# A change to a kernel

A Trainium2 kernel in raw Bass. Each change is traced through the code before it is run; then its result is given, and at the end why.

## The inputs

From the reference program:

~~~python
D_MODEL = 1024
BATCH = 1
SEQ = 128
DEPTH = 2
DEC_BATCH = 1
DEC_SEQ = 256
PAST_LEN = 128
GRID_W = 64
N_EVEN = (DEPTH + 1) // 2
N_ODD = DEPTH // 2
CHUNK = 128
Q_BLOCK = 128
RET_HEADS = 4
RET_DK = 128
RET_DV = 128
ML_HEADS = 4
ML_DK = 128
ML_DV = 128
GQA_HEADS = 8
GQA_KV_HEADS = 2
GQA_HD = 64
DIFF_HEADS = 4
DIFF_DH = 64
ROPE_THETA = 10000.0
PEER_HEADS = 8
N_KEYS = 128
N_EXPERTS = N_KEYS * N_KEYS
PK_DIM = 256
PK_TOPK = 16
PEER_BLOCK = 128
N_MOD = 6
ALPHA = (2 * DEPTH) ** 0.25
BETA = (8 * DEPTH) ** -0.25
LN_EPS = 1e-5
RMS_EPS = 1e-6
EVEN_WIDTHS = (RET_HEADS * RET_DK, RET_HEADS * RET_DK, RET_HEADS * RET_DV, RET_HEADS * RET_DV,
               ML_HEADS * ML_DK, ML_HEADS * ML_DK, ML_HEADS * ML_DV, ML_HEADS * ML_DV, 4 * ML_HEADS)
EVEN_IN = sum(EVEN_WIDTHS)
EVEN_MIX = RET_HEADS * RET_DV + ML_HEADS * ML_DV
ODD_IN = sum(ODD_WIDTHS)
ODD_MIX = GQA_HEADS * GQA_HD + DIFF_HEADS * 2 * DIFF_DH
~~~

The reference program's inputs, by name, type and shape:

~~~text
x_prompt: float32 [1, 128, 1024]
x_sample: float32 [1, 256, 1024]
state_ret: float32 [1, 1, 2, 4, 128, 128]
state_mlstm_C: float32 [1, 1, 2, 4, 128, 128]
state_mlstm_n: float32 [1, 1, 2, 4, 128]
state_mlstm_m: float32 [1, 1, 2, 4]
cache_gqa_k: float32 [1, 1, 128, 2, 64]
cache_gqa_v: float32 [1, 1, 128, 2, 64]
cache_diff_k: float32 [1, 1, 128, 4, 2, 64]
cache_diff_v: float32 [1, 1, 128, 4, 128]
c: float32 [1, 1024]
c_ctx: float32 [1024]
ada_w: float32 [2, 1024, 6144]
ada_b: float32 [2, 6144]
ln_g: float32 [2, 2, 1024]
ln_b: float32 [2, 2, 1024]
even_w_in: float32 [1, 1024, 4112]
even_b_gate: float32 [1, 16]
ret_decay_logit: float32 [1, 2, 4]
ret_gn_g: float32 [1, 512]
ml_gn_g: float32 [1, 512]
even_w_out: float32 [1, 1024, 1024]
odd_w_in: float32 [1, 1024, 2304]
q_norm_g: float32 [1, 64]
k_norm_g: float32 [1, 64]
diff_lambda: float32 [1, 4, 64]
diff_subln_g: float32 [1, 128]
odd_w_out: float32 [1, 1024, 1024]
peer_w_q: float32 [2, 1024, 2048]
peer_sub_keys: float32 [2, 2, 128, 128]
peer_u: float32 [2, 16384, 1024]
peer_v: float32 [2, 16384, 1024]
~~~

## The kernel

This version passes the check below. Parts that the changes do not touch are left out, as marked.

~~~python
from contextlib import ExitStack
import math
import numpy as np
import concourse.bass as bass
from concourse import mybir
from concourse.alu_op_type import AluOpType as ALU
F32 = mybir.dt.float32
F32R = mybir.dt.float32r
BF16 = mybir.dt.bfloat16
F16 = mybir.dt.float16
U32 = mybir.dt.uint32
ACT = mybir.ActivationFunctionType
AX = mybir.AxisListType.X
P = 128
D = 1024
KB = D // P
# ... lines 17 to 19 left out
N_MOD = 6
H = 4
HW = H * P
# ... lines 23 to 27 left out
CH = 512
EVEN_CH = 256
JC = 4
ADA_CH = N_MOD * D // CH
# ... lines 32 to 41 left out
C_IDENT, C_IOTA, C_KEEPF, C_KEEPB, C_RELF, C_RELB = (P * n for n in range(6))
# ... lines 43 to 49 left out
        self.eng, self.sem, self.n = eng, sem, 0
# ... lines 51 to 58 left out
def build(nc, I, O):
# ... lines 60 to 69 left out
    def sb(st, name, shape, dt=F32):
        return st.enter_context(nc.sbuf_tensor(unique(name), shape, dt))
    def ps(st, name, shape, dt=F32):
        return st.enter_context(nc.psum_tensor(unique(name), shape, dt))
    def sem(st, name):
        s = nc.alloc_semaphore(unique(name))
        taken_sems.append(s)
        return s
    with top:
        X = sb(top, "X", [P, TT, D])
        CST = sb(top, "CST", [P, C_ALL])
# ... lines 81 to 87 left out
        ROOM = -(-nc.sbuf_base // 32) * 32
        WD = nc.dram_tensor("spread_gates", [P, TD // TG, N_KEYS, TG], F32).ap()
        GROW = [nc.dram_tensor(f"gate_row{n}", [1, 2 * D], F32).ap() for n in range(2 * DEPTH)]
        ident = CST[:, C_IDENT:C_IDENT + P]
        iota = CST[:, C_IOTA:C_IOTA + P]
        FIRST = 2 * ADA_CH // N_MOD * 2
        HALF_COLS = CH // 2
        def ada_half(l, m):
            n, hf = divmod(m, 2)
# ... lines 97 to 103 left out
        def cond_slot(k, q):
            return CTZ[:, k, 6 - 2 * q:14 - 2 * q]
        def part_columns(pe, PM, ROW, PICK, row, part, turned):
            to = PM[:, part * 16:part * 16 + 16].rearrange("p (q c j) -> p c q j", q=4, c=2)
            for c in range(2):
                mm = pe.matmul(to[:, c], ROW[:, row, c * P:(c + 1) * P], PICK[:, 0:8], start=True, stop=True)
            mm.then_inc(turned, 1)
        def mod_add(dve, v, l, PM, a, b):
            c = slice(a * KB, b * KB)
            v.seq(dve.tensor_tensor(MOD[:, l, c, :], PM[:, 2 * a * KB:2 * b * KB].rearrange("p (c j) -> p c j", j=2),
                                    B[:, (l * N_MOD + a) * KB:(l * N_MOD + b) * KB].unsqueeze(2).broadcast_to([P, (b - a) * KB, 2]), ALU.add))
            for part in (1, 4):
                if a <= part < b:
                    m = MOD[:, l, part * KB:(part + 1) * KB, :]
                    v.seq(dve.tensor_scalar_add(m, m, 1.0))
# ... lines 119 to 129 left out
        def even_project(first_ada, HT, HH, HL, W, w_in, QKT, RV, RG, MVA, MO, LI, FF, RT, rows, KR, MHR, MLR):
# ... lines 131 to 135 left out
            with ExitStack() as st:
                SLOTS, PARTS, NCH = len(w_in), 2, 8 * HW // EVEN_CH
# ... lines 138 to 144 left out
                EX = sb(st, "decay_exp", [P, 2 * H, P])
# ... lines 146 to 148 left out
                AW = sb(st, "ada_w_ring", [P, 2, KB, HALF_COLS])
# ... lines 150 to 153 left out
                ROW = sb(st, "mod_rows", [P, 2, HALF_COLS])
                PICK = sb(st, "mod_pick", [P, 32])
# ... lines 156 to 159 left out
                SU = EX[:, :, :].rearrange("p (d h) e -> p d h e", d=2)
# ... lines 161 to 172 left out
                PR = ps(st, "mod_row_ps", [P, 2, CH])
                PM = ps(st, "mod_ps", [P, N_MOD * KB * 2])
# ... lines 175 to 180 left out
                aw_in = [sem(st, f"ada_w_in{n}") for n in range(2)]
# ... lines 182 to 192 left out
                aw_used, row_ready, turned, rows_zero, pick_made, gate_mod, gate_stored, gate_landed = (
                    sem(st, n) for n in ("ada_w_used", "row_ready", "turned", "rows_zero", "pick_made", "gate_mod", "gate_row_stored",
                                         "gate_rows_landed"))
# ... lines 196 to 205 left out
                def _(sp):
# ... lines 207 to 217 left out
                    for n in range(NCH):
                        if n >= 2:
                            sp.wait_ge(aw_used, n - 1)
                        sp.dma_start(AW[:, n % 2], ada_half(0, FIRST + n)).then_inc(aw_in[n % 2], 16)
                        if n + SLOTS < NCH:
                            sp.wait_ge(w_lo, n + 1)
                            sp.dma_start(W[:, n % SLOTS], I["even_w"][n + SLOTS]).then_inc(w_in[n % SLOTS], 16)
# ... lines 225 to 257 left out
                def _(pe):
# ... lines 259 to 265 left out
                    pe.wait_ge(rows_zero, 2)
# ... lines 267 to 294 left out
                    def ret_begin(h):
                        if h:
                            pe.wait_ge(o_taken, h)
# ... lines 298 to 333 left out
                    pe.wait_ge(pick_made, 1)
# ... lines 335 to 357 left out
                    for n in range(NCH):
# ... lines 359 to 377 left out
                        pe.wait_ge(aw_in[n % 2], 16 * (n // 2 + 1))
# ... lines 379 to 381 left out
                        if q == 0 and g:
                            pe.wait_ge(row_ready, g)
# ... lines 384 to 387 left out
                        mm.then_inc(aw_used, 1)
                        if g and q == 0:
                            pe.wait_ge(row_ready, g)
# ... lines 391 to 410 left out
                    pe.wait_ge(row_ready, REST // 4)
                    part_columns(pe, PM, ROW, PICK, (REST // 4 - 1) % 2, N_MOD - 1, turned)
                @block.scalar
                def _(act):
                    def high_part(n):
                        act.wait_ge(w_in[n % SLOTS], 16 * (n // SLOTS + 1))
                        if n >= PARTS:
                            act.wait_ge(item_done, items(n - PARTS + 1))
                        act.activation(WH[:, n % PARTS], W[:, n % SLOTS], ACT.Copy).then_inc(w_hi, 1)
# ... lines 420 to 436 left out
                    def ret_rows(h):
                        act.wait_ge(o_done, h + 1)
                        act.activation(QKT[:, h, :], PJ[:, 2, 0:T], ACT.Copy).then_inc(o_taken, 1)
# ... lines 440 to 442 left out
                    def first_rows(i):
# ... lines 444 to 446 left out
                        act.activation(ROW[:, i % 2, :], PR[:, i % 2, 0:HALF_COLS], ACT.Copy).then_inc(first_row, 1)
# ... lines 448 to 471 left out
                    for n in range(NCH):
                        for i in range(items(n + 1) - items(n)):
# ... lines 474 to 481 left out
                            src, at = row_bank(item), slice(half * EVEN_CH, (half + 1) * EVEN_CH)
                            heads = slice(half * PER, (half + 1) * PER)
                            if what == 0:
                                act.activation(RV[:, t, heads, :], src.rearrange("p (h e) -> p h e", h=PER), ACT.Copy).then_inc(item_taken, 1)
                            elif what == 1:
                                g = half * TT + t
                                act.activation(RG[:, t, at], src, ACT.Copy).then_inc(rg_in, 1)
                                if g >= 2:
                                    act.wait_ge(sig_done, g - 1)
                                act.activation(SG[:, g % 2, :], src, ACT.Sigmoid).then_inc(item_taken, 1)
                            elif what == 2:
                                act.activation(MVA[:, t, heads, 0:P], src.rearrange("p (h e) -> p h e", h=PER), ACT.Copy).then_inc(item_taken, 1)
                            else:
                                act.activation(MO[:, t, at], src, ACT.Sigmoid).then_inc(item_taken, 1)
# ... lines 496 to 507 left out
                        if n % 4 == 3:
                            g = n // 4
                            act.wait_ge(aw_used, n + 1)
                            if g >= 2:
                                act.wait_ge(turned, g - 1)
                            act.activation(ROW[:, g % 2, :], PR[:, 0, 0:HALF_COLS], ACT.Copy).then_inc(row_ready, 1)
# ... lines 514 to 540 left out
                def _(dve):
                    def low_part(n):
                        dve.wait_ge(w_hi, n + 1)
                        dve.tensor_tensor(WL[:, n % PARTS], W[:, n % SLOTS], WH[:, n % PARTS].bitcast(F32), ALU.subtract).then_inc(w_lo, 1)
# ... lines 545 to 555 left out
                    def run_maxima():
# ... lines 557 to 568 left out
                        dve.tensor_tensor(NM[:, :], BB[:, :], MM[:, :], ALU.add).then_inc(m_ready, 1)
# ... lines 570 to 588 left out
                    def head_stats(h):
                        dve.wait_ge(o_taken, h + 1)
# ... lines 591 to 628 left out
                    for n in range(2):
                        dve.memset(PR[:, n, :], 0.0).then_inc(rows_zero, 1)
# ... lines 631 to 638 left out
                    dve.tensor_reduce(PICK[:, :], ident.rearrange("p (j c) -> p c j", j=4), AX, ALU.add).then_inc(pick_made, 1)
# ... lines 640 to 730 left out
        def fold_tile(act, PO, HT, t, turned, taken, halves=1):
# ... lines 732 to 755 left out
        def norm_half(dve, v, f, t, half, S, stay=False):
# ... lines 757 to 770 left out
        def restore_x(pool, LN, row_in, step, done):
            pool.wait_ge(row_in, 32)
            for t in range(TT):
                pool.tensor_tensor(X[:, t, :], X[:, t, :], LN[:, 0, :], ALU.mult).then_inc(step, 1)
                pool.wait_ge(step, t + 1)
                pool.tensor_tensor(X[:, t, :], X[:, t, :], LN[:, 1, :], ALU.add).then_inc(done, 1)
# ... lines 777 to 819 left out
        def tail_dve(dve, v, PF, HT, HH, HL, S, root_in, root_out, scaled, x_turned, x_taken, half_taken, h_hi_rest, h_lo):
# ... lines 821 to 823 left out
            dve.tensor_scalar(x, x, S[2][:, 2, 2:3], S[2][:, 2, 3:4], ALU.mult, ALU.add).then_inc(scaled, 1)
# ... lines 825 to 846 left out
        def out_project_even(MIX, MH, MHR, MLR, WHA, WHB, W, w_at, l, HH, HL, ahead, behind, follow):
            WQ, wq_in, WQH, U, u_in, UH, PH_, PQ = follow
            with ExitStack() as st:
# ... lines 850 to 869 left out
                PIECES = [(n, k) for half in (0, 4) for n in range(2) for k in (half, half + 2)]
# ... lines 871 to 880 left out
                def _(pe):
# ... lines 882 to 888 left out
                    def products(t, n, k):
                        if t == 0 and k % 2 == 0:
                            pe.wait_ge(w_lo, PIECES.index((n, k)) + 1)
# ... lines 892 to 897 left out
                    def first_products():
                        to = slice(0, P)
                        for part, (m, w) in enumerate(((MHR[:, :, to], WH[0, 0]), (MLR[:, 0], WH[0, 0]), (MHR[:, :, to], WL[:, 0]))):
                            for k in range(H):
                                if part == 2 and k % 2 == 0:
                                    pe.wait_ge(w_lo, PIECES.index((0, k)) + 1)
# ... lines 904 to 1031 left out
        def out_project_split(MIX, MH, W, w_at, w_in, l, HH, HL, ahead, behind, follow):
            WQ, wq_in, WQH, U, u_in, UH, PH_, PQ = follow
            with ExitStack() as st:
# ... lines 1035 to 1051 left out
                PIECES = 2 * KB // 2
# ... lines 1053 to 1201 left out
        class Map:
            def __init__(self, base, size):
                self.base, self.size = base, size
            def at(self, name, offset, shape, dt=F32):
# ... lines 1206 to 1211 stand in the diff
        IN_TURN = [2 if h % 6 == 2 else 1 for h in range(GATE_N)]
        assert SEL_N + sum(TAIL_N) + sum(IN_TURN) + LAST_N == EARLY
        def hidden_products(pe, PH_, UH, UL, HH, HL, n, uh, ul, g_done, h_done):
# ... lines 1215 to 1224 left out
        def peer_front(l, M, shared, rows, ada):
            (HH, HL, U, UH, UL, HG, V0, W0, PH_, HD, u_in, uh, ul, h_done, g_done, w0_in, WQ, KEY, wq_in, key_in, hg_out, WQH, PQ) = shared
            PICK0, IDIG, IDXV, IDXG, ACT0 = rows
            with ExitStack() as st:
# ... lines 1229 to 1268 left out
                w_out = [sem(st, f"w_stored{n}") for n in range(2)]
                early = ExitStack()
# ... lines 1271 to 1277 stand in the diff
                    PM = ps(early, "mod_ps", [P, N_MOD * KB * 2])
                    aw_in = [sem(st, f"ada_w_in{n}") for n in range(SLOTS)]
                    aw_used, row_done, row_ready, mod_turned, rows_zero, pick_made, mod_made = (sem(st, n) for n in (
                        "ada_w_used", "row_done", "row_ready", "mod_turned", "rows_zero", "pick_made", "mod_made"))
                early.close()
                PT = ps(st, "pick_ps", [P, CH])
# ... lines 1284 to 1290 stand in the diff
                    return I["ada_w"][ada * ADA_CH + n][:, 4 * kg:4 * kg + 4, 256 * hf:256 * hf + 256]
                @block.sync
                def _(sp):
# ... lines 1294 to 1305 left out
                    if ada is not None:
                        for m in range(SLOTS):
                            sp.dma_start(AW[:, m], ada_piece(m)).then_inc(aw_in[m], 16)
                    gates_at = SEL_N + sum(TAIL_N)
                    for n in range(EARLY):
# ... lines 1311 to 1316 left out
                        if ada is not None and n < SEL_N:
                            for m in range(3 * n + SLOTS, min(3 * n + SLOTS + 3, PIECES)):
                                sp.wait_ge(aw_used, m - SLOTS + 1)
                                sp.dma_start(AW[:, m % SLOTS], ada_piece(m)).then_inc(aw_in[m % SLOTS], 16)
# ... lines 1321 to 1332 left out
                def _(pool):
                    restore_x(pool, LN, ln_in, x_step, x_back)
                    if ada is not None:
                        pool.wait_ge(aw_used, PIECES)
# ... lines 1337 to 1339 left out
                def _(pe):
# ... lines 1341 to 1363 left out
                    def mod_piece(m):
                        half, kg = divmod(m, 2)
                        pe.wait_ge(aw_in[m % SLOTS], 16 * (m // SLOTS + 1))
                        g, q = divmod(half, 4)
                        if kg == 0 and q == 0 and g >= 2:
                            pe.wait_ge(row_ready, g - 1)
                        for i in range(4):
                            mm = pe.matmul(PR[32 * i:32 * i + 8, g % 2, 0:256], cond_slot(4 * kg + i, q), AW[:, m % SLOTS, i, :],
# ... lines 1372 to 1378 stand in the diff
                        part_columns(pe, PM, ROW, PICK, g % 2, g, mod_turned)
                    def hidden(n):
                        if n < 2:
# ... lines 1382 to 1386 left out
                    def picks(t):
# ... lines 1388 to 1390 left out
                        for kind in range(3):
                            mm = pe.transpose(PT[:, kind * P:(kind + 1) * P], GS[:, t, kind, :], ident)
# ... lines 1393 to 1404 left out
                    for b in range(SEL_N):
                        query(b)
                        if ada is not None:
                            if b == 0:
                                pe.wait_ge(rows_zero, 2)
                                pe.wait_ge(pick_made, 1)
# ... lines 1411 to 1415 left out
                        if ada is not None:
                            for g in range(parts_by(b - 2) if b >= 2 else 0, parts_by(b - 1) if b else 0):
                                mod_turn(g)
                        if b >= 2 or ada is None:
# ... lines 1420 to 1426 stand in the diff
                        for _ in range(few):
                            hidden(n)
                            n += 1
                        if t < TT:
                            if t == 0:
                                pe.wait_ge(s_taken, SEL_N)
                            if t == 0 and ada is not None:
# ... lines 1434 to 1443 left out
                    assert n == EARLY + 1
                @block.scalar
                def _(act):
# ... lines 1447 to 1472 left out
                    def mod_row(g):
                        act.wait_ge(aw_used, 8 * g + 8)
                        if g >= 2:
                            act.wait_ge(mod_turned, g - 1)
                        act.activation(ROW[:, g % 2, :], PR[:, g % 2, 0:256], ACT.Copy).then_inc(row_ready, 1)
# ... lines 1478 to 1527 left out
                def _(dve):
# ... lines 1529 to 1645 left out
                    if ada is not None:
                        for n in range(2):
                            dve.memset(PR[:, n, :], 0.0).then_inc(rows_zero, 1)
                        dve.tensor_reduce(PICK[:, :], ident.rearrange("p (j c) -> p c j", j=4), AX, ALU.add).then_inc(pick_made, 1)
# ... lines 1650 to 1652 left out
                    for b in range(SEL_N):
                        low_part(b + 1)
                        if b + 2 < SEL_N:
# ... lines 1656 to 1660 left out
                    n = SEL_N + 1
                    low_part(n)
                    select_keys(SEL_N - 1)
# ... lines 1664 to 1668 left out
                    low_part(n + 3)
                    v.seq(dve.tensor_copy(IB[:, :, :, :], IX[:, :, :, :]))
                    digit_pairs()
# ... lines 1672 to 1679 stand in the diff
                    low_part(n + 4)
                    v.mark(dve.tensor_copy(IOB[:, :], iota))
                    n += 5
# ... lines 1683 to 1714 left out
        def peer_experts(l, M, shared, rows, out, behind, follow):
            (HH, HL, U, UH, UL, HG, V0, W0, PH_, HD, u_in, uh, ul, h_done, g_done, w0_in, WQ, KEY, wq_in, key_in, hg_out, WQH, PQ) = shared
            PICK0, IDIG, IDXV, IDXG, ACT0 = rows
            with ExitStack() as st:
# ... lines 1719 to 1735 left out
                if out is None:
                    NHH, NHL, OW, ow_in, OWH, OWL, Z = follow
                    ow_hi, ow_lo, h_hi, h_ready, first_done, first_taken = (sem(st, n) for n in (
                        "odd_w_hi_ready", "odd_w_lo_ready", "next_h_hi", "next_h_ready", "first_odd_done", "first_odd_taken"))
                V, W = (V0, V1), (W0, W1)
                PO = ps(st, "out_ps", [P, TT, 2, CH])
# ... lines 1742 to 1823 left out
                def _(pe):
                    def outs(o, t, columns=(0, 1)):
# ... lines 1826 to 1854 left out
                    for o in range(LATE, N_KEYS):
                        pe.wait_ge(a_done, o + 1)
                        pe.wait_ge(vl, o + 1)
                        outs(o, 1, (0,)).then_inc(f_half, 1)
                        outs(o, 1, (1,)).then_inc(f_done, 1)
# ... lines 1860 to 1878 left out
                def _(act):
# ... lines 1880 to 1908 left out
                    if out is None:
# ... lines 1910 to 1922 left out
                        for t in range(2):
                            act.wait_ge(first_done, t + 1)
                            act.activation(Z[:, t, 0:OW[0].shape[-1]], PH_[:, t, 0:OW[0].shape[-1]], ACT.Copy).then_inc(first_taken, 1)
# ... lines 1926 to 1932 left out
                def _(pool):
# ... lines 1934 to 1982 left out
                    if out is not None:
                        pool.wait_ge(row_in, 32)
                        for t in range(TT - 1):
# ... lines 1986 to 1989 left out
                            pool.tensor_tensor(x, x, LN[:, 1, :], ALU.add).then_inc(x_ready, 1)
# ... lines 1991 to 1998 left out
                def _(dve):
# ... lines 2000 to 2081 left out
                    else:
                        x, t = X[:, TT - 1, :], TT - 1
                        dve.wait_ge(row_in, 32)
                        for half in range(2):
# ... lines 2086 to 2088 left out
                            dve.scalar_tensor_tensor(x[:, c], f, S[2][:, t, 2:3], LN[:, 1, c], ALU.mult, ALU.add).then_inc(x_last, 1)
# ... lines 2090 to 2132 left out
        def odd_project(HH, HL, W, w_in, WH, WL, Z, GS, LN, ctx):
            with ExitStack() as st:
                SLOTS, PARTS, NW = len(w_in), 2, W[0].shape[-1]
                NCH = Z.shape[-1] // NW
# ... lines 2137 to 2153 left out
                def _(sp):
                    sp.dma_start(LN[:, 0, :], spread(I["ln_g"][0, 1:2, :], D)).then_inc(ln_in, 16)
                    sp.dma_start(LN[:, 1, :], spread(I["ln_b"][0, 1:2, :], D)).then_inc(ln_in, 16)
                    for n in range(READY_LOW + SLOTS, NCH):
                        sp.wait_ge(w_lo, 2 * (n - SLOTS - READY_LOW) + 2)
                        sp.dma_start(W[n % SLOTS], I["odd_w"][n]).then_inc(w_in[n % SLOTS], 16)
# ... lines 2160 to 2169 left out
                    sp.dma_start(O["new_gk"], Z[:, 0, 512:640]).then_inc(out_st, 16)
                    sp.dma_start(O["new_dk"], Z[:, 0, 1152:1664]).then_inc(out_st, 16)
                    sp.dma_start(O["new_gv"], Z[:, 0, 1664:1792]).then_inc(out_st, 16)
                    sp.dma_start(O["new_dv"], Z[:, 0, 1792:2304]).then_inc(out_st, 16)
# ... lines 2174 to 2199 left out
                def _(act):
                    def high_part(n):
                        act.wait_ge(w_in[n % SLOTS], 16 * (n // SLOTS + 1))
                        act.wait_ge(done, TT * (n - PARTS + 1) - TAKEN)
                        for a in range(0, KB, 4):
                            act.activation(WH[n % PARTS][:, a:a + 4], W[n % SLOTS][:, a:a + 4], ACT.Copy).then_inc(w_hi, 1)
                    act.dma_start(QG[:, :], spread(I["qk_norm_g"], 2 * HD)).then_inc(g_in, 16)
                    for n in range(NCH):
                        if READY <= n + 1 < NCH:
                            high_part(n + 1)
                        for t in range(TT):
# ... lines 2211 to 2214 left out
                            act.activation(Z[:, t, n * NW:(n + 1) * NW], PJ[:, item % 4, 0:NW], ACT.Copy).then_inc(taken, 1)
# ... lines 2216 to 2219 left out
                def _(dve):
# ... lines 2221 to 2226 left out
                    def mean_squares():
# ... lines 2228 to 2232 left out
                        dve.tensor_scalar(MS[:, :, :], MS[:, :, :], 1.0 / HD, RMS_EPS, ALU.mult, ALU.add).then_inc(root_in, 1)
# ... lines 2234 to 2243 left out
                    def rotate():
                        dve.wait_ge(taken, TT * ROPE_CH - TAKEN)
                        for t in range(TT):
                            if t:
# ... lines 2248 to 2256 left out
                                v.mark(dve.tensor_tensor(x[:, :, :, 1, :], r[2], r[3], ALU.add))
                                v.wait()
                            for g in range(2):
                                ins = dve.tensor_copy(GS[:, t, g * HD:(g + 1) * HD], Z[:, t, 512 + (1 - g) * HD:512 + (2 - g) * HD])
# ... lines 2261 to 2267 left out
                    for n in range(NCH):
                        if READY <= n + 1 < NCH:
                            low_part(n + 1)
                        if n == QK_CH:
                            mean_squares()
# ... lines 2273 to 2279 stand in the diff
                CK, CV, LB, SG, c_in, l_in = ctx
                E = sb(st, "exp_s", [P, 2, 2, 3 * P])
                ET = sb(st, "exp_t", [P, 2, 2, 3 * P])
                MX = sb(st, "row_max", [P, 2, 2, 2])
                SB = 4
                SU = sb(st, "row_sum", [P, SB, 2, 2])
# ... lines 2286 to 2292 left out
                PO = ps(st, "o_ps", [P, 2, CH])
                (squared, root_set, v_step, turned, turn_taken, turn_taken_v, l_sum, l_exp, s_done, m_ready, e_done, t_done, t_taken, o_done, o_taken,
# ... lines 2295 to 2300 stand in the diff
                def width(n):
# ... lines 2302 to 2307 stand in the diff
                         + [(KT[:, 1, :], [GS[:, t, :] for t in range(TT)] + [CK[:, 1, :]])]
                         + [(KT[:, 2 + b, :], [Z[:, t, 1152 + b * P:1152 + (b + 1) * P] for t in range(TT)] + [CK[:, 2 + b, :]])
                            for b in range(4)])
                def banks(n):
# ... lines 2312 to 2318 stand in the diff
                        if n >= 4:
                            pe.wait_ge((turn_taken, turn_taken_v)[n % 2], (n - 4) // 2 + 1)
                        if n == 8:
                            pe.wait_ge(c_in, 96)
                        for k, x in enumerate(src):
                            mm = pe.transpose(banks(n)[:, k * P:(k + 1) * P], x, ident)
# ... lines 2325 to 2327 left out
                    def scores(n):
                        t, units = GROUPS[n]
# ... lines 2330 to 2338 left out
                        mm.then_inc(s_done, 1)
                    def weighted(n):
                        t, units = GROUPS[n]
# ... lines 2342 to 2348 stand in the diff
                                for i in range(blocks):
                                    off = (u // 2) * HD if u < 4 else P + (u - 4) * P
# ... lines 2351 to 2363 stand in the diff
                        for c in range(2):
                            for i in range(used(n) // P):
                                mm = pe.transpose(PT[:, c, i * P:(i + 1) * P], E[:, n % 2, c, i * P:(i + 1) * P], ident)
# ... lines 2367 to 2369 left out
                    weighted(len(GROUPS) - 1)
                @block.scalar
                def _(act):
                    act.wait_ge(l_sum, 1)
                    act.activation(NL[:, 0:2], NL[:, 0:2], ACT.Exp).then_inc(l_exp, 1)
                    for n, (dst, src) in enumerate(TURNS):
                        if n % 2 == 0:
                            act.wait_ge(turned, n + 1)
                            act.activation(dst, banks(n)[:, 0:len(src) * P], ACT.Copy).then_inc(turn_taken, 1)
                    def exps(n):
# ... lines 2380 to 2382 left out
                        if n >= SB:
                            act.wait_ge(o_taken, n - SB + 1)
                        for m in range(len(GROUPS[n][1])):
                            at = slice(m * width(n), (m + 1) * width(n))
                            for c in range(2):
                                ins = act.activation(E[:, n % 2, c, at], PS[:, n % 2, c, at], ACT.Exp, scale=HD ** -0.5,
                                                     bias=MX[:, n % 2, c, m:m + 1], accum_out=SU[:, n % SB, c, m:m + 1])
                        ins.then_inc(e_done, 1)
                    def square(n):
                        t, units = GROUPS[n]
                        for u in units:
                            if u >= 4:
                                act.wait_ge(o_taken, n + 1)
                                act.activation(SQ[:, u - 4, :], MIX[:, t, u, :], ACT.Square, accum_out=MS[:, t, u - 4:u - 3]).then_inc(squared, 1)
# ... lines 2397 to 2400 left out
                    for n in range(len(GROUPS)):
                        if n + 1 < len(GROUPS):
                            exps(n + 1)
                        act.wait_ge(t_done, n + 1)
# ... lines 2405 to 2410 stand in the diff
                            for first in range(TT - 1):
                                roots(first)
                    act.wait_ge(root_set, 1)
                    act.activation(ROOT[:, :], ROOT[:, :], ACT.Sqrt)
                    for n in range(len(GROUPS) - 3, len(GROUPS)):
# ... lines 2416 to 2418 left out
                def _(dve):
                    v = Steps(dve, v_step)
                    dve.wait_ge(l_in, 32)
                    l = LB[:, :].rearrange("p (a b e) -> p a b e", a=2, b=2)
                    v.seq(dve.tensor_tensor(TMP[:, 0, :].rearrange("p (a e) -> p a e", a=2), l[:, :, 0, :], l[:, :, 1, :], ALU.mult))
# ... lines 2424 to 2429 stand in the diff
                            dve.tensor_copy(dst, banks(n)[:, 0:len(src) * P]).then_inc(turn_taken_v, 1)
                    def maxes(n):
                        many = len(GROUPS[n][1])
# ... lines 2433 to 2435 left out
                        mx = MX[:, n % 2, :, 0:many]
                        v.seq(dve.tensor_reduce(mx, PS[:, n % 2, :, 0:used(n)].rearrange("p c (m k) -> p c m k", m=many), AX, ALU.max))
                        dve.tensor_scalar_mul(mx, mx, -HD ** -0.5).then_inc(m_ready, 1)
# ... lines 2439 to 2451 stand in the diff
                                ins = dve.tensor_scalar(MIX[:, t, u, HD:P], outs[m][:, P:P + HD], su[:, 1, m:m + 1], None, ALU.mult)
                                if m + 1 < many:
                                    v.mark(ins)
                        else:
                            for m in range(many):
                                v.mark(dve.tensor_scalar(TMP[:, (n + m) % 2, :], outs[m][:, P:2 * P], su[:, 1, m:m + 1], None, ALU.mult))
                            v.wait()
                            for m, u in enumerate(units):
                                ins = dve.scalar_tensor_tensor(MIX[:, t, u, :], outs[m][:, 0:P], su[:, 0, m:m + 1], TMP[:, (n + m) % 2, :],
                                                               ALU.mult, ALU.add)
                                if m + 1 < many:
                                    v.mark(ins)
                        ins.then_inc(o_taken, 1)
                    def head_roots(t):
                        dve.wait_ge(squared, H * (t + 1))
                        dve.tensor_scalar(MS[:, t, :], MS[:, t, :], 1.0 / P, RMS_EPS, ALU.mult, ALU.add).then_inc(root_in, 1)
                    def head_gains(t):
                        dve.wait_ge(root_out, t + 1)
                        v.seq(dve.reciprocal(MS[:, t, :], MS[:, t, :]))
                        for h in range(H):
                            m = MIX[:, t, 4 + h, :]
# ... lines 2473 to 2475 left out
                    for n in range(1, len(GROUPS)):
                        maxes(n)
                        if n == 1:
                            dve.wait_ge(l_exp, 1)
                            v.seq(dve.tensor_tensor(NL[:, 2:3], NL[:, 1:2], NL[:, 0:1], ALU.subtract))
# ... lines 2481 to 2492 stand in the diff
                    dve.wait_ge(scaled, TT * H)
        def mlstm(QKT, MVA, MO, MIX, rows, ahead, W, w_in, WH):
            NM, MM, COL, MC, WIN, WOLD = (rows[n] for n in ("m_rows", "run_max", "cols", "m_cols", "w_in", "w_old"))
            with ExitStack() as st:
# ... lines 2497 to 2628 left out
                def _(pool):
# ... lines 2630 to 2633 left out
                    for n in range(N):
                        t, h = divmod(n, H)
                        pool.wait_ge(num_taken, n + 1)
                        pool.tensor_tensor(MIX[:, t, h, :], HB[:, n % 4, :], MO[:, t, h * P:(h + 1) * P], ALU.mult).then_inc(mixed, 1)
                    pool.wait_ge(mixed, N)
                @block.vector
                def _(dve):
# ... lines 2641 to 2698 left out
                    for n in range(N):
# ... lines 2700 to 2704 left out
                        dve.scalar_tensor_tensor(HB[:, n % 4, :], PN[n % 4][:, 256:256 + P], DEN[:, n % 4, 1:2], HB[:, n % 4, :],
                                                 ALU.mult, ALU.add).then_inc(num_taken, 1)
                    dve.wait_ge(num_taken, N)
        with ExitStack() as ev:
# ... lines 2709 to 2740 left out
            with ExitStack() as pr:
                SLOTS = 2
                HH = sb(pr, "h_hi", [P, KB, T], F32R)
                HL = sb(pr, "h_lo", [P, KB, T], F32R)
                W = sb(pr, "even_w_ring", [P, SLOTS, KB, EVEN_CH])
                w_in = [sem(pr, f"even_w_in{n}") for n in range(SLOTS)]
                even_project(first_ada, HT, HH, HL, W, w_in, QKT, RV, RG, MVA, MO, LI, FF, RT, rows, KR, MHR, MLR)
            MIX = sb(ev, "mix", [P, TT, H, P])
            wo_at = -(-nc.sbuf_base // 32) * 32
            WO = sb(ev, "w_out", [P, 2, KB, CH])
            wo_in = sem(ev, "w_out_in")
            mlstm(QKT, MVA, MO, MIX, rows, [(WO[:, n], I["even_w_out"][n], wo_in) for n in range(2)], WO, wo_in, WHA)
            renew_semaphores(wo_in)
# ... lines 2754 to 2757 left out
        OW = [nc.alloc_sbuf_tensor_at(unique("odd_w_slot"), [P, KB, 384], F32, offset=ROOM + o)[:, :, :] for o in (77824, 93696)]
# ... lines 2759 to 2761 left out
        OWH, OWL = ([nc.alloc_sbuf_tensor_at(unique(n), [P, KB, 384], F32R, offset=ROOM + ODD_SPLIT + o + 24576 * i)[:, :, :] for i in range(2)]
                    for n, o in (("odd_w_hi", 0), ("odd_w_lo", 12288)))
        Z = nc.alloc_sbuf_tensor_at(unique("odd_rows"), [P, TT, 2304], F32, offset=ROOM + 36864)[:, :, :]
        peer(0, bufs, None, [(OW[n], I["odd_w"][n], ow_in[n]) for n in range(2)], (*next_h, OW, ow_in, OWH, OWL, Z))
        with ExitStack() as od:
# ... lines 2767 to 2769 left out
            END = nc.sbuf_usable_end // 32 * 32 - 7168
            ctx = tuple(nc.alloc_sbuf_tensor_at(unique(n), shape, F32, offset=END + o)[(slice(None),) * len(shape)] for n, shape, o in (
                ("ctx_k", [P, 6, P], 0), ("ctx_v", [P, 5 * P], 3072), ("lambda_rows", [P, 4 * HD], 5632), ("subln_gain", [P, P], 6656)))
            ctx += tuple(sem(od, n) for n in ("cache_in", "lambda_in"))
            assert nc.sbuf_base == ROOM + 36864
            sb(od, "odd_rows_room", [P, TT, 2304])
            GS = sb(od, "gk_swapped", [P, TT, P])
            MIX = sb(od, "mix", [P, TT, 2 * H, P])
            with ExitStack() as pr:
                slab = sb(pr, "odd_w_room", [P, (93696 + 12288 - 78336) // 4])
                LN = nc.alloc_sbuf_tensor_at(unique("ln_rows"), [P, 2, D], F32, offset=ROOM + 66048)[:, :, :]
                odd_project(HH, HL, OW, ow_in, OWH, OWL, Z, GS, LN, ctx)
            renew_semaphores(*ctx[4:])
# ... lines 2783 to 2789 stand in the diff
                              (WQ, wq_in, WQH, U, u_in, UH, PH_, PQ))
        peer(1, bufs, O["y"])
# ... lines 2792 to 2809 left out
        at = pos[t * P:(t + 1) * P]
# ... lines 2811 to 2870 left out
    I = {n: nc.dram_tensor(f"in_{n}", v.shape, mybir.dt.from_np(v.dtype), kind="ExternalInput").ap()
         for n, v in arrays.items()}
# ... lines 2873 to 2881 left out
~~~

## The check

Each version is built for the chip and then run in the instruction-level simulator with its race detector on. The run must end, and the outputs must be finite and agree with the reference within bounds. A version can fail by a data race, a semaphore race, a deadlock, NaN or inf, wrong values, a read of memory that it has not written, or a refusal by the build. The simulator fills memory that was never written with NaN and refuses most reads of bytes that still belong to an earlier tile.

## Change 1, to the kernel above

~~~diff
--- before.py
+++ after.py
@@ -1206,6 +1206,7 @@
                 n = math.prod(shape[1:]) * (2 if dt in (BF16, F16) else 4)
                 assert offset % 32 == 0 and offset + n <= self.size, (name, offset, n, self.size)
                 return nc.alloc_sbuf_tensor_at(unique(name), shape, dt, offset=self.base + offset)[(slice(None),) * len(shape)]
+        ADA_FRONT, ADA_PARTS = 3, 8
         EARLY = 64
         SEL_N = 2 * PH
         TAIL_N, GATE_N, LAST_N = (11, 4, 4, 4), TD // 16, 6
@@ -1271,7 +1272,7 @@
                 ps(early, "q_room", [P, 2, CH])
                 PS = ps(early, "score_ps", [P, CH])
                 if ada is not None:
-                    PIECES, SLOTS = 4 * ADA_CH, 4
+                    PIECES, SLOTS = ADA_FRONT * ADA_PARTS, 4
                     AW = M.at("ada_w_ring", M.v0, [P, SLOTS, 4, 256])
                     ROW, PICK = take["mod_rows"], take["mod_pick"]
                     PR = ps(early, "mod_row_ps", [P, 2, CH])
@@ -1284,7 +1285,7 @@
                 PW = ps(st, "spread_ps", [P, 4, CH])
                 block = st.enter_context(nc.Block())
                 def parts_by(b):
-                    return min(3 * b + 3, 4 * ADA_CH) // 8
+                    return min(3 * b + 3, ADA_FRONT * ADA_PARTS) // ADA_PARTS
                 def ada_piece(m):
                     half, kg = divmod(m, 2)
                     n, hf = divmod(half, 2)
@@ -1372,7 +1373,7 @@
                                            start=(kg == 0 and q == 0), stop=(kg == 1 and q == 3))
                         mm.then_inc(aw_used, 1)
                     def mod_pieces(b):
-                        for m in range(3 * b, 3 * b + 3):
+                        for m in range(3 * b, min(3 * b + 3, PIECES)):
                             mod_piece(m)
                     def mod_turn(g):
                         pe.wait_ge(row_ready, g + 1)
@@ -1420,7 +1421,7 @@
                             hidden(b)
                     scores(SEL_N - 1)
                     if ada is not None:
-                        for g in range(parts_by(SEL_N - 2), N_MOD):
+                        for g in range(parts_by(SEL_N - 2), ADA_FRONT):
                             mod_turn(g)
                     n = SEL_N
                     for t, few in enumerate(TAIL_N):
@@ -1672,8 +1673,8 @@
                     low_part(n + 4)
                     n += 2
                     if ada is not None:
-                        dve.wait_ge(mod_turned, N_MOD)
-                        mod_add(dve, v, ada, PM, 0, N_MOD)
+                        dve.wait_ge(mod_turned, ADA_FRONT)
+                        mod_add(dve, v, ada, PM, 0, ADA_FRONT)
                         dve.sem_inc(mod_made, 1)
                     low_part(n + 3)
                     softmax_out()
@@ -2273,7 +2274,7 @@
                         if n == QK_CH + 1:
                             norms()
                     rotate()
-        def attend(Z, GS, MIX, ctx, ahead):
+        def attend(Z, GS, MIX, ctx, ahead, ada):
             with ExitStack() as st:
                 QT = sb(st, "q_t", [P, 8, T])
                 KT = sb(st, "k_t", [P, 6, 4 * P])
@@ -2295,6 +2296,14 @@
                  root_in, root_out, scaled) = (
                     sem(st, n) for n in ("squared", "root_set", "v_step", "turned", "turn_taken", "turn_taken_v", "l_sum", "l_exp", "s_done",
                                          "m_ready", "e_done", "t_done", "t_taken", "o_done", "o_taken", "root_in", "root_out", "scaled"))
+                AW_SLOTS = 4
+                AW = sb(st, "ada_w_ring", [P, AW_SLOTS, 4, 256])
+                ROW = sb(st, "mod_rows", [P, 1, 256])
+                PICK = sb(st, "mod_pick", [P, 32])
+                PR, PM = PO[:, 1, 0:256], PO[:, 1, 256:256 + N_MOD * KB * 2]
+                aw_in = [sem(st, f"ada_w_in{n}") for n in range(AW_SLOTS)]
+                aw_used, row_ready, mod_turned, rows_zero, pick_made = (sem(st, n) for n in (
+                    "ada_w_used", "row_ready", "mod_turned", "rows_zero", "pick_made"))
                 block = st.enter_context(nc.Block())
                 GROUPS = [(0, (u, u + 1)) for u in range(0, 8, 2)] + [(t, (u,)) for t in (1, 2) for u in range(8)]
                 ROOT_AT = 16
@@ -2302,6 +2311,15 @@
                     return P if GROUPS[n][0] == 0 else 3 * P
                 def used(n):
                     return len(GROUPS[n][1]) * width(n)
+                def output(n):
+                    return PO[:, n % 2, :] if n < PROMPT else PO[:, 0, n % 2 * 256:n % 2 * 256 + 256]
+                PROMPT, MOD_AT, MOD_EACH = 4, 6, 4
+                PIECES = (N_MOD - ADA_FRONT) * ADA_PARTS
+                assert PIECES == 2 * MOD_EACH * (N_MOD - ADA_FRONT) and MOD_AT + PIECES // 2 < len(GROUPS)
+                def ada_piece(m):
+                    half, kg = divmod(ADA_FRONT * ADA_PARTS + m, 2)
+                    n, hf = divmod(half, 2)
+                    return I["ada_w"][ada * ADA_CH + n][:, 4 * kg:4 * kg + 4, 256 * hf:256 * hf + 256]
                 TURNS = ([(QT[:, b, :], [Z[:, t, b * P:(b + 1) * P] for t in range(TT)]) for b in range(4)]
                          + [(QT[:, 4 + b, :], [Z[:, t, 640 + b * P:640 + (b + 1) * P] for t in range(TT)]) for b in range(4)]
                          + [(KT[:, 0, :], [Z[:, t, 512:640] for t in range(TT)] + [CK[:, 0, :]])]
@@ -2312,7 +2330,12 @@
                     return PS[:, n // 2 % 2, n % 2, :]
                 @block.sync
                 def _(sp):
+                    for m in range(AW_SLOTS):
+                        sp.dma_start(AW[:, m], ada_piece(m)).then_inc(aw_in[m], 16)
                     load_ahead(sp, ahead)
+                    for m in range(AW_SLOTS, PIECES):
+                        sp.wait_ge(aw_used, m - AW_SLOTS + 1)
+                        sp.dma_start(AW[:, m % AW_SLOTS], ada_piece(m)).then_inc(aw_in[m % AW_SLOTS], 16)
                 @block.tensor
                 def _(pe):
                     for n, (dst, src) in enumerate(TURNS):
@@ -2342,7 +2365,7 @@
                         blocks = width(n) // P
                         pe.wait_ge(t_taken, n + 1)
                         if n >= 2:
-                            pe.wait_ge(o_taken, n - 1)
+                            pe.wait_ge(o_taken, n if n == PROMPT + 1 else n - 1)
                         for m, u in enumerate(units):
                             for c in range(2):
                                 w = HD if u < 4 else P
@@ -2351,13 +2374,34 @@
                                     src = Z[:, 0, 1664 + off:1664 + off + w] if t == 0 else (
                                         Z[:, 1 + i, 1664 + off:1664 + off + w] if i < 2 else CV[:, off:off + w])
                                     at = (2 * m + c) * P
-                                    mm = pe.matmul(PO[:, n % 2, at:at + w], ET[:, n % 2, c, (m + i) * P:(m + i + 1) * P], src,
+                                    mm = pe.matmul(output(n)[:, at:at + w], ET[:, n % 2, c, (m + i) * P:(m + i + 1) * P], src,
                                                    start=(i == 0), stop=(i == blocks - 1))
                         mm.then_inc(o_done, 1)
+                    def mod_piece(m):
+                        half, kg = divmod(m, 2)
+                        q = half % 4
+                        pe.wait_ge(aw_in[m % AW_SLOTS], 16 * (m // AW_SLOTS + 1))
+                        for i in range(4):
+                            mm = pe.matmul(PR[32 * i:32 * i + 8, :], cond_slot(4 * kg + i, q), AW[:, m % AW_SLOTS, i, :],
+                                           start=(kg == 0 and q == 0), stop=(kg == 1 and q == 3))
+                        mm.then_inc(aw_used, 1)
+                    def modulation(n):
+                        g, r = divmod(n - MOD_AT, MOD_EACH)
+                        if n < MOD_AT or n > MOD_AT + PIECES // 2:
+                            return
+                        if n == MOD_AT:
+                            pe.wait_ge(rows_zero, 1)
+                            pe.wait_ge(pick_made, 1)
+                        if r == 0 and g:
+                            pe.wait_ge(row_ready, g)
+                            part_columns(pe, PM, ROW, PICK, 0, ADA_FRONT + g - 1, mod_turned)
+                        for m in range(2 * (n - MOD_AT), min(2 * (n - MOD_AT) + 2, PIECES)):
+                            mod_piece(m)
                     scores(0)
                     for n in range(len(GROUPS)):
                         if n + 1 < len(GROUPS):
                             scores(n + 1)
+                        modulation(n)
                         pe.wait_ge(e_done, n + 1)
                         if n >= 1:
                             pe.wait_ge(t_taken, n)
@@ -2405,6 +2449,12 @@
                         if n >= 2:
                             act.wait_ge(o_done, n - 1)
                         act.activation(ET[:, n % 2, :, 0:used(n)], PT[:, :, 0:used(n)], ACT.Copy).then_inc(t_taken, 1)
+                        g, r = divmod(n - MOD_AT, MOD_EACH)
+                        if r == MOD_EACH - 1 and 0 <= g < N_MOD - ADA_FRONT:
+                            act.wait_ge(aw_used, ADA_PARTS * (g + 1))
+                            if g:
+                                act.wait_ge(mod_turned, g)
+                            act.activation(ROW[:, 0, :], PR, ACT.Copy).then_inc(row_ready, 1)
                         if n >= 3:
                             square(n - 3)
                         if n == ROOT_AT:
@@ -2424,6 +2474,7 @@
                     dve.tensor_reduce(NL[:, 0:2], TMP[:, 0, :].rearrange("p (a e) -> p a e", a=2), AX, ALU.add).then_inc(l_sum, 1)
                     v.seq(dve.tensor_scalar_mul(SG[:, :], SG[:, :], 1.0 - LAM_INIT))
                     dve.memset(ROOT[:, :], 1.0).then_inc(root_set, 1)
+                    dve.tensor_reduce(PICK[:, :], ident.rearrange("p (j c) -> p c j", j=4), AX, ALU.add).then_inc(pick_made, 1)
                     for n, (dst, src) in enumerate(TURNS):
                         if n % 2:
                             dve.wait_ge(turned, n + 1)
@@ -2439,13 +2490,13 @@
                     def heads(n):
                         t, units = GROUPS[n]
                         many = len(units)
-                        b, su = n % 2, SU[:, n % SB, :, 0:many]
+                        su = SU[:, n % SB, :, 0:many]
                         dve.wait_ge(e_done, n + 1)
                         v.seq(dve.reciprocal(su, su))
                         if units[0] >= 4:
                             v.seq(dve.tensor_scalar(su[:, 1, :], su[:, 1, :], NL[:, 2:3], None, ALU.mult))
                         dve.wait_ge(o_done, n + 1)
-                        outs = [PO[:, b, 2 * m * P:2 * (m + 1) * P] for m in range(many)]
+                        outs = [output(n)[:, 2 * m * P:2 * (m + 1) * P] for m in range(many)]
                         if units[0] < 4:
                             for m, u in enumerate(units):
                                 v.mark(dve.tensor_scalar(MIX[:, t, u, 0:HD], outs[m][:, 0:HD], su[:, 0, m:m + 1], None, ALU.mult))
@@ -2481,12 +2532,17 @@
                             v.seq(dve.tensor_scalar_add(NL[:, 2:3], NL[:, 2:3], -LAM_INIT))
                         if n >= 2:
                             heads(n - 2)
+                        if n - 2 == PROMPT - 1:
+                            dve.wait_ge(o_taken, PROMPT)
+                            dve.memset(PR, 0.0).then_inc(rows_zero, 1)
                         if n - 2 in (ROOT_AT, ROOT_AT + 1):
                             head_gains(n - 2 - ROOT_AT)
                         if n == ROOT_AT:
                             for first in range(TT - 1):
                                 head_roots(first)
                     heads(len(GROUPS) - 2)
+                    dve.wait_ge(mod_turned, N_MOD - ADA_FRONT)
+                    mod_add(dve, v, ada, PM, ADA_FRONT, N_MOD)
                     heads(len(GROUPS) - 1)
                     head_roots(TT - 1)
                     head_gains(TT - 1)
@@ -2783,7 +2839,7 @@
             wo_at = -(-nc.sbuf_base // 32) * 32
             WO = sb(od, "w_out", [P, 2, KB, CH])
             wo_in = sem(od, "w_out_in")
-            attend(Z, GS, MIX, ctx, [(WO[:, n], I["odd_w_out"][n], wo_in) for n in range(2)])
+            attend(Z, GS, MIX, ctx, [(WO[:, n], I["odd_w_out"][n], wo_in) for n in range(2)], 1)
             bufs = peer_buffers(1)
             M, HH, HL, U, HG, WQ, KEY, u_in, wq_in, key_in, WQH, UH, PH_, PQ, wq, u, key = bufs
             out_project_split(MIX, MT, WO, wo_at, wo_in, 1, HH, HL, [wq(0), key, u(0), wq(1)], [u(1)],
~~~

### Trace

1. Hunks in order.
   - Adds `ADA_FRONT, ADA_PARTS = 3, 8`.
   - `peer_front`: `PIECES` goes from 48 to 24; `parts_by`, `mod_pieces`, the final `mod_turn` loop, the `mod_turned` wait and `mod_add` are cut to parts 0..2.
   - `attend` gains `ada`, SBUF tiles `AW` (4 slots), `ROW`, `PICK`, views `PR` and `PM` inside `PO[:, 1]`, and nine semaphores.
   - `output(n)`: groups from 4 on use halves of `PO[:, 0]`. `ada_piece` covers pieces 24..47.
   - Sync loads `AW`. Tensor: changed `o_taken` wait, new `mod_piece` and `modulation`.
   - Scalar copies `PR` to `ROW`. Vector makes `PICK`, reads `output(n)`, zeroes `PR`, runs `mod_add` for parts 3..5.
   - The caller passes 1.

2. `peer_front` counts. `ADA_CH` is 12, so the old total was 48 and the new one is 24. Block 0 runs pieces 0..2, block 7 runs 21..23, block 8 has `range(24, 24)` and block 9 `range(27, 24)`, both empty. `parts_by(2)`=1, `parts_by(7)`=3, `parts_by(8)`=3. Turns 0, 1, 2 are issued by the in-loop ranges, since block 9 ends at `parts_by(8)`=3; the final loop is `range(3, 3)`. `mod_turned` reaches 3, as the vector engine expects. The scalar calls of `mod_row` and the consumers of `mod_made` are left out, so nothing is claimed of them.

3. Does `attend` address the right weights? Piece 0 gives `divmod(24, 2)` = (12, 0), then n=6, hf=0: the first chunk of part 3. Piece 23 gives `divmod(47, 2)` = (23, 1), n=11, hf=1: the last. `q = half % 4` is consistent because 12 is a multiple of 4. The indices hold.

4. `AW` ring. Slot m%4 is first filled without a wait; piece 4 waits `aw_used` ≥ 1 and lands on `aw_in[0]` at 32, which the matmul of piece 4 awaits as 16*(1+1). Piece 23 waits `aw_used` ≥ 20. One DMA per slot semaphore is in flight at a time, so the full 16 of each shows its landing.

5. Modulation schedule. n=6 runs pieces 0, 1; n=9 runs 6, 7; n=17 runs 22, 23; n=18 has g=3, r=0 and turns part 5, with no pieces. Scalar copies rows at n=9, 13, 17 after `aw_used` 8, 16, 24. Could tensor at n=10 wait for ever on `row_ready` ≥ 1? Scalar's trip 9 needs `exps(10)` (scores 10, issued in trip 9; `o_taken` ≥ 7), `t_done` ≥ 10 (trip 9) and `o_done` ≥ 8 (`weighted(7)`, trip 8). All precede it. `mod_turned` ≥ 1 for the copy at n=13 comes from trip 10. Vector's wait for 3 follows `heads(18)`, and turn 3 is in tensor trip 18. No cycle appears in these lines.

6. Bank 1 sharing. `PR` takes columns 0..255, `PM` 256..351. A `start` matmul of `part_columns` clears the written-bits of the whole bank: does it break an open sum in `PR`? It runs only at r == 0, after the preceding part's row was copied (`row_ready`), and the next piece has kg=0, q=0 and starts anew. `mod_add` reads `PM` columns 48..95, exactly parts 3, 4, 5. The unwritten 0..47 are not read. Scalar reads `PR` after `aw_used`, and tensor does not touch the bank again until `row_ready`. Bank 1 is ordered.

7. Who writes `PR` rows outside 32i..32i+7? The vector memset does, after `dve.wait_ge(o_taken, PROMPT)`, so groups 1 and 3 have been read out of bank 1. Tensor waits `rows_zero` at n=6, and no later group uses bank 1. `PICK` is built before `pick_made`, also awaited at n=6. fp32 into PSUM is legal for the memset.

8. Bank 0 sharing. From group 4, `output(n)` is `PO[:, 0, n % 2 * 256 : ...+256]`. A group of one unit needs 2*128 = 256 columns, so bytes fit. But successive groups now lie in the same 2 KiB bank over the same 128 partitions, where before they alternated banks. The Trainium skill, on PSUM, says a TensorE write and a VectorE read of one bank and quadrant must not overlap, even at disjoint columns. So is `weighted(n)` ordered after the vector engine's read of group n-1?
   - n=4: waits `o_taken` ≥ 3; group 3 sits in bank 1. Group 2, in bank 0, is taken. Ordered.
   - n=5: `n == PROMPT + 1`, waits `o_taken` ≥ 5, so group 4 is taken. Ordered.
   - n=6: the condition is false, so the wait is `o_taken` ≥ 5, which covers groups 0..4. Group 5, at columns 256..511 of bank 0, may still be under read in `heads(5)` while `weighted(6)` writes columns 0..255 of the same bank.

9. Does another wait order n=6? Tensor trip 7 issues `scores(8)`, `modulation(7)`, then `pe.wait_ge(e_done, 8)`, the wait on `t_taken`, transposes of group 7 and `weighted(6)`, which waits `t_taken` ≥ 7. `e_done` ≥ 8 means `exps(7)` ran, hence (m_ready) `maxes(7)`. In vector order, trip 7 is `maxes(7)` and then `heads(5)`. So `maxes(7)` proves `heads(4)` only, and `heads(5)` comes right after it. `modulation(7)` waits on `aw_in` alone. Scalar's `t_taken` 7 belongs to its trip 6, whose printed waits (`o_taken` ≥ 4 in `exps(7)`, `t_done`, `o_done`) do not reach `o_taken` 6; `square(3)` has no unit from 4 up. Lines 2380 to 2382 and 2330 to 2338 are left out, but they are old code, written when group n-1 sat in another bank.

10. A later trip, n=12: the wait is `o_taken` ≥ 11, groups 0..10; `heads(11)` reads half 1 while `weighted(12)` writes half 0. Last, n=19: `o_taken` ≥ 18 leaves `heads(18)` unordered; vector runs it late, with only `heads(19)` depending on tensor. The gap holds for every group from 6 on; only trip 5 was closed.

11. Other new operands: `ROW[:, 0]`, one row buffer, is rewritten only after `mod_turned` ≥ g. SBUF growth is about 17.5 KiB per partition; the total cannot be formed from the printed lines.

12. Weighing. The counts, the ring, the bank 1 handover and the waits close. What remains is bank 0: a tensor write and a vector read of the same bank with no ordering from group 6 to 19, on the ordinary schedule where `heads(n-1)` follows `maxes(n+1)` directly. It should be met first at `weighted(6)` against `heads(5)`. Bytes are disjoint, so values alone would not show it; the bank conflict should. Forecast: a race through a PSUM bank conflict. A smaller risk is space in `attend`, whose total is not printed.

Verdict before the run: it fails with a data race (chance of passing: 12 in 100).

### Result

The version failed with a data race.

~~~text
PsumBankConflict: PSUM bank conflict (core 0): PE WRITE(o_ps_1) and the earlier DVE READ(o_ps_1) both use PSUM bank 6, partitions 0-31, and nothing orders them: the earlier instruction is DVE instruction #1607 and engine PE is only synchronized with DVE instructions through #1604.
Prior Instruction I-16545 : DVE TensorScalarPtr out=[dt.float32@mix_2_set+1216:[[3072, 128], [1, 64]]] in=[dt.float32@o_ps_1_set+384:[[1024, 128], [1, 64]], dt.float32@row_sum_1_set+6:[[16, 128], [1, 1]]] op0=AluOpType.mult reverse0=False op1=AluOpType.bypass reverse1=False apply_transpose=False is_tensor_scalar_addr=False is_scalar_tensor_tensor=False is_tensor_tensor_scan=False negate_second_output=False  update:S[o_taken_2]++1
Current Instruction I-15861 :  PE Matmult wait:S[o_taken_2]>=5 out=[dt.float32@o_ps_1_set:[[1024, 128], [1, 64]]] in=[dt.float32@odd_rows_1_3346_set+4032:[[6912, 128], [1, 64]], dt.float32@exp_t_1_set:[[1536, 128], [1, 128]]] start_tensor_calc=True stop_tensor_calc=False tile_size=(128, 128) tile_position=(0, 0) 
~~~

## Trying a fix

Step 8 found it: the PE write at `o_ps_1_set`, waiting `o_taken_2` >= 5, is `weighted(6)`; the DVE read at +384, instruction #1607, is `heads(5)`. Every group after `PROMPT` must wait `o_taken` >= n; the condition supplies that only for 5.

~~~diff
--- before.py
+++ after.py
@@ -2366,5 +2366,5 @@
                         pe.wait_ge(t_taken, n + 1)
                         if n >= 2:
-                            pe.wait_ge(o_taken, n if n == PROMPT + 1 else n - 1)
+                            pe.wait_ge(o_taken, n if n > PROMPT else n - 1)
                         for m, u in enumerate(units):
                             for c in range(2):
~~~

From group 5 on, each write to bank 0 follows the last read of the group before; group 4 needs only groups 0 to 2, since group 3 used bank 1. `heads(n - 1)` needs `weighted(n - 1)` and earlier scores, and `heads(18)` precedes the `mod_turned` wait, so no cycle shows. What remains is a hidden fault: a left-out early consumer of layer 1's parts 3 to 5, or a deadlock through an unprinted wait. Chance of passing: 86 in 100.

The patched version passed the check.

The run confirms that bank 0 is now ordered and that nothing in `attend` deadlocks or runs out of space; it was in the simulator, not on a chip. The patch cures the fault: `weighted(n)` from n=6 now follows `heads(n - 1)`, and that overlap is what it gives up. Group 4 keeps its shorter wait, as group 3 sits in bank 1. No part of the change is undone.

## Why change 1 failed

The deciding rule is from the Trainium skill's page on PSUM, and the message enforces it: a TensorE write and a VectorE read must not meet in one bank and quadrant, even at disjoint columns. By that page overlap raises `PSUM_COLLISION` and mostly spoils the read, so the results on a chip can be wrong (not run there).

In the passing kernel the `n - 1` wait sufficed because `PO[:, n % 2, at:at + w]` alternated banks.

The trace in hindsight. The forecast was right, by the right cause. Step 8 decided it and step 9 ruled out other orderings, setting lines 2330 to 2338 and 2380 to 2382 aside unseen; the message confirms that for the pair at n=6. Later groups are not run as failures.

Step 6, "The unwritten 0..47": groups 1 and 3 wrote bank 1 columns 256 to 303; only the modulation leaves them alone.

Step 9, "`square(3)` has no unit from 4 up": group 3 holds units 6 and 7, so it waits `o_taken` ≥ 4, still short of 6.

Step 10, "only `heads(19)` depending on tensor": `heads(18)` waits `o_done`, and the `mod_turned` wait follows it.

Step 11, "about 17.5 KiB": 16384 + 1024 + 128 = 17536 bytes, 17.125 KiB.

The patched version settles space and deadlock in the simulator.

To carry over. When a change packs PSUM outputs that alternated banks into halves of one bank, recheck every trip's wait: wherever the write of group n and the read-out of group n-1 share a 32-partition quadrant of the bank, a wait must order one after the other, though their columns are disjoint.
